# A change to a kernel

A Trainium2 kernel in Tile. Each change is traced through the code before it is run; then its result is given, and at the end why.

## The inputs

From the reference program:

~~~python
D_MODEL = 1024
BATCH = 1
SEQ = 256
DEPTH = 1
MEM_LEN = 256
HEAD_DIM = 64
N_HEADS = D_MODEL // HEAD_DIM
N_KV_GROUPS = 4
HEADS_PER_GROUP = N_HEADS // N_KV_GROUPS
CMP_BLOCK = 32
CMP_STRIDE = 16
SEL_BLOCK = 64
SEL_TOP_N = 16
WINDOW = 512
Q_BLOCK = 128
SEL_Q_CHUNK = 16
CONV_CH = D_MODEL
CONV_WIDTH = 31
X_HEADS = 4
X_HEAD_DIM = D_MODEL // X_HEADS
D_FF = int(math.ceil(8 * D_MODEL / 3 / 256)) * 256
REL_BUCKETS = 32
REL_MAX_DIST = 128
EPS = 1e-6
SPLIT_SIZES = (
    2 * CONV_CH,
    N_HEADS * HEAD_DIM,
    N_KV_GROUPS * HEAD_DIM,
    N_KV_GROUPS * HEAD_DIM,
    N_KV_GROUPS * HEAD_DIM,
    N_KV_GROUPS * HEAD_DIM,
    N_KV_GROUPS * HEAD_DIM,
    N_KV_GROUPS * HEAD_DIM,
    3 * N_HEADS,
    D_MODEL,
    D_MODEL,
)
N_IN = sum(SPLIT_SIZES)
SPLIT_POINTS = tuple(int(v) for v in np.cumsum(SPLIT_SIZES)[:-1])
D_MIX = D_MODEL
D_A = D_MIX // 2
D_B = D_MIX - D_A
A_GROUPS = 8
A_GROUP_DIM = D_A // A_GROUPS
CHUNK = 128
B_HEADS = 8
N_KEYS = 128
def setup_inputs(seed=0):
    out = dict(first_inputs(seed))
    for name, value in second_inputs(seed + 1).items():
        if name != "x":
            out[name + "_2"] = value
    return out
def setup_inputs(seed=0):
    import zlib
    import numpy as np
    out = dict(_drawn_inputs(seed))
    spreads = {}
    factors = {'norm_mix_g': 3.104,
     'conv_ln_g': 2.726,
     'norm_x_g': 6.649,
     'ln_v_g_2': 10.55,
     'ln_v_b_2': 9.861,
     'b_spatial_2': 10.412,
     'out_norm_a_g_2': 10.774,
     'out_norm_b_g_2': 10.305,
     'norm2_g_2': 9.936,
     'final_norm_g_2': 8.178,
     'conv_dw_b': 3.234,
     'conv_ln_b': 4.726,
     'norm_ffn_g': 4.305}
    for name, (base, spread) in spreads.items():
        noise = np.random.default_rng([zlib.crc32(name.encode()), seed]).standard_normal(out[name].shape)
        drawn = base * np.exp(spread * noise) if base else spread * noise
        out[name] = __import__('jax').numpy.asarray(drawn.astype(out[name].dtype))
    for name, factor in factors.items():
        out[name] = (out[name] * factor).astype(out[name].dtype)
    return out
~~~

## The kernel

This version passes the check below. Parts that the changes do not touch are left out, as marked.

~~~python
import math
from collections import deque
from contextlib import ExitStack
import numpy as np
import concourse.bass as bass
import concourse.tile as tile
from concourse import mybir
from concourse._compat import with_exitstack
from concourse.masks import make_identity
F32 = mybir.dt.float32
F32R = mybir.dt.float32r
U32 = mybir.dt.uint32
BF16 = mybir.dt.bfloat16
ACTF = mybir.ActivationFunctionType
# ... lines 15 to 17 left out
P = 128
S = 256
D = 1024
KK = D // P
DFF = 2816
EPS = 1e-6
NEG = -1e30
CW = 31
# ... lines 26 to 28 left out
class Stream:
    def __init__(self, nc, raws, pairs, chunks, plain):
        self.nc, self.free, self.pairs, self.chunks, self.plain = nc, list(raws), pairs, chunks, plain
        self.n_loaded = self.n_split = self.n_used = 0
        self.raw, self.parts, self.late = deque(), deque(), []
        self.ahead = len(pairs) - 1
        self.kept = self.retired = None
    def load(self):
        while self.free and self.n_loaded < len(self.chunks):
            src = self.chunks[self.n_loaded][1]
            buf = self.free.pop(0)
            n = src.shape[1]
            self.nc.sync.dma_start(out=buf[:, 0:n], in_=src)
            self.raw.append((buf, n))
            self.n_loaded += 1
    def release(self, buf):
        if buf is self.retired:
            self.retired = None
        else:
            self.free.append(buf)
# ... lines 49 to 54 left out
    def split(self, upto):
        while self.n_split < min(upto, len(self.chunks)):
            self.load()
            buf, n = self.raw.popleft()
            raw = buf[:, 0:n]
            if self.chunks[self.n_split][0] in self.plain:
                self.parts.append(raw)
                self.kept = buf
            else:
                pair = self.pairs.pop(0)
                self.pairs.append(pair)
                hi, lo = (t[:, 0:n] for t in pair)
                self.nc.scalar.copy(out=hi, in_=raw)
                self.nc.vector.tensor_tensor(out=lo, in0=raw, in1=hi.bitcast(F32), op=ALU.subtract)
                self.parts.append((hi, lo))
                self.release(buf)
                self.load()
            self.n_split += 1
    def give_back(self):
        self.release(self.kept)
        self.load()
    def add_pair(self, pair):
        self.pairs.insert(0, pair)
        self.ahead += 1
    def drop_pair(self, pair):
        self.pairs = [p for p in self.pairs if p is not pair]
        self.ahead -= 1
    def flush(self):
        late, self.late = self.late, []
        for f in late:
            f()
    def defer(self, f):
        self.late.append(f)
    def next(self, name, ahead=None):
        assert self.chunks[self.n_used][0] == name, (self.chunks[self.n_used][0], name)
        self.split(self.n_used + 1 + (self.ahead if ahead is None else ahead))
        self.n_used += 1
        self.flush()
        return self.parts.popleft()
def drive(g):
    return next(g, "end") != "end"
@with_exitstack
def tile_model(ctx: ExitStack, tc: tile.TileContext, I: dict, out: bass.AP, dbg=None):
    nc = tc.nc
    V, A, T = nc.vector, nc.scalar, nc.tensor
    ctx.enter_context(tc.manual_schedule())
    bg = deque()
    def run_bg(budget):
        while bg and budget > 0:
            cost, f = bg.popleft()
            f()
            budget -= cost
# ... lines 107 to 112 left out
    const = ctx.enter_context(tc.tile_pool(name="const", bufs=1))
    xnt_p = ctx.enter_context(tc.tile_pool(name="xnt", bufs=1))
# ... lines 115 to 118 left out
    def listed(*names):
        for nm in names:
            if isinstance(nm, tuple):
                nm, at = nm
                chunks.append((nm, I[nm][at]))
            elif len(I[nm].shape) == 2:
# ... lines 125 to 135 stand in the diff
    raws = fixed(const, 3, F32, "raw")
    dense = ctx.enter_context(ExitStack())
    par = dense.enter_context(tc.tile_pool(name="par", bufs=1))
    st = Stream(nc, raws, list(zip(his, los)), chunks, ("mem", "cmp_w1"))
    def mm_tile():
        return ps_mm.tile([P, 512], F32, tag="mm", name="mm")
    def tp_tile():
        return ps_tp.tile([P, 512], F32, tag="tp", name="tp")
    ident = const.tile([P, P], F32, name="ident")
    make_identity(nc, ident)
    expo = const.tile([P, 2], F32, name="expo")
    nc.gpsimd.memset(expo, -0.5)
    x_dram = tc.dram_tile([P, 2, D], F32, name="x_dram")
    def split3(hi, lo, src):
        A.copy(out=hi, in_=src)
        V.tensor_tensor(out=lo, in0=src, in1=hi.bitcast(F32), op=ALU.subtract)
# ... lines 152 to 173 left out
    def cols2(name, ah, al, evac, ahead=None):
        w = st.next(name, ahead)
        ps = mm_tile()
        form2(ps[:, 0:S], w, ah, al, 0)
        yield
        form2(ps[:, S:2 * S], w, ah, al, 1)
        st.defer(lambda: evac(ps))
        yield
    def cols1(name, ah, al, evac):
        pp = [mm_tile(), mm_tile()]
        for c in range(2):
            w = st.next(name)
            for tt in range(2):
                form1(pp[tt], w, ah, al, 4 * c, 4, tt, 0, 512, c == 0, c == 1)
                if c == 1:
                    st.defer(lambda tt=tt: evac(tt, pp[tt]))
                yield
# ... lines 191 to 197 stand in the diff
            for tt in range(2):
                for hf in range(2):
# ... lines 200 to 203 left out
        for tt in range(2):
            for hf in range(2):
# ... lines 206 to 220 stand in the diff
    def rms_scale(pool, dst, src, width, gain):
        junk = pool.tile([P, D], BF16, tag="junk", bufs=1, name="junk")
        ss = pool.tile([P, 1], F32, tag="ss", name="ss")
        A.activation(out=junk[:, 0:width], in_=src, func=ACTF.Square, accum_out=ss)
        rstd_of(ss, ss, 1.0 / width, 1)
        V.scalar_tensor_tensor(out=dst, in0=src, scalar=ss, in1=gain, op0=ALU.mult, op1=ALU.mult)
    def transpose_split(src, hh, hl, tt, by=None):
# ... lines 228 to 240 left out
    res = dense.enter_context(tc.tile_pool(name="res", bufs=1))
    ht_p = dense.enter_context(tc.tile_pool(name="ht", bufs=1))
    wk = dense.enter_context(tc.tile_pool(name="wk", bufs=2))
    def x_tile():
# ... lines 245 to 251 stand in the diff
        return t
    def new_ht():
        hh = ht_p.tile([P, KK, S], F32R, tag="hh", name="hh")
# ... lines 255 to 261 stand in the diff
            c = slice(hf * 512, (hf + 1) * 512)
# ... lines 263 to 283 stand in the diff
    cbias = m1.tile([P, 2, 16, 16], F32, name="cbias")
# ... lines 285 to 301 stand in the diff
    brev = []
    for n, tag in enumerate(("cacc", "qT")):
# ... lines 304 to 309 stand in the diff
    for n, nm in enumerate(("conv_dw_b", "conv_ln_g", "conv_ln_b")):
        nc.gpsimd.dma_start(out=cvec[:, n, :], in_=I[nm])
# ... lines 312 to 317 left out
    cw2 = m1.tile([64, 2, 64], F32, name="cw2")
    nc.gpsimd.dma_start(out=cw2, in_=I["cmp_w2"])
# ... lines 320 to 357 stand in the diff
    def conv_tap(j, w):
        V.scalar_tensor_tensor(out=cacc[:, j, :], in0=vpad[:, j, w:w + S], scalar=dww[:, j, w:w + 1],
# ... lines 360 to 366 stand in the diff
                for w in range(CW):
                    for i in (j - 1, j):
                        bg.append((0.4, (lambda i=i: conv_first(i)) if w == 0 else (lambda i=i, w=w: conv_tap(i, w))))
# ... lines 370 to 375 stand in the diff
    nsa = res.tile([P, 2, D], F32, tag="x", name="nsa")
    nsah = nsa.rearrange("p t (h d) -> p t h d", h=16)
    zkv = m1.tile([P, 2, 4, S], F32, tag="ynew", name="zkv")
# ... lines 379 to 385 stand in the diff
                nc.gpsimd.dma_start(out=zkv[0:64, n, g, :], in_=src)
                nc.gpsimd.dma_start(out=zkv[64:P, n, g, 0:S - 1], in_=src[:, 1:S])
        return evac
    for n in range(2):
        all_of(cols2("w_c", hh, hl, z_evac(n)), 1.2)
    qT = m1.tile([P, 8, S], F32, tag="qT", name="qT")
# ... lines 392 to 397 stand in the diff
    nc.gpsimd.memset(zs, 0.0)
    cw1 = st.next("cmp_w1").rearrange("p (n l e) -> p n l e", n=2, l=16)
    def compress():
# ... lines 401 to 410 left out
        w2d = m2.tile([P, 4, P], F32, tag="pT", name="w2d")[0:64, 0, :].rearrange("p (a d) -> p a d", a=2)
        V.tensor_copy(out=w2d, in_=bc(cw2[:, 0:1, :], [64, 2, 64]))
        ps = tp_tile()
        T.matmul(out=ps[:, 0:64], lhsT=w2d.rearrange("p a d -> p (a d)"),
                 rhs=zs[:, 0, :, :].rearrange("p g n -> p (g n)"), start=True, stop=True)
        V.tensor_copy(out=kcT.rearrange("p g n -> p (g n)"), in_=ps[:, 0:64])
        for hf in range(2):
            zr = m2.tile([P, 4, P], F32, tag="pT", name="zr")[0:64, 0, :].rearrange("p (h n) -> p h n", h=8)
# ... lines 419 to 422 left out
            V.tensor_tensor(out=vbd[:, hf, :, :], in0=bc(ps[:, 0:64].unsqueeze(1), [P, 8, 64]),
                            in1=bc(bd16.unsqueeze(2), [P, 8, 64]), op=ALU.mult)
# ... lines 425 to 431 stand in the diff
            o = ((g // 2) * 4 + r) * 16
            T.matmul(out=pss[g % 2][:, o:o + 16], lhsT=qT[po:po + 64, (g // 2) * 4 + r, tt * P:(tt + 1) * P],
                     rhs=kcT[po:po + 64, g, :], start=True, stop=True)
        sc = m2.tile([P, 512], F32, tag="sn", name="csc")[:, 0:256].rearrange("p (h n) -> p h n", h=16)
        for e in range(2):
            V.tensor_tensor(out=sc.rearrange("p (g e r) n -> p g e (r n)", g=2, e=2)[:, :, e],
                            in0=pss[e][:, 0:128].rearrange("p (g m) -> p g m", g=2),
                            in1=cbias[:, tt].rearrange("p (g e r) n -> p g e (r n)", g=2, e=2)[:, :, e], op=ALU.add)
        mx = m2.tile([P, 16], F32, tag="cmx", name="cmx")
        V.tensor_reduce(out=mx, in_=sc, axis=AX.X, op=ALU.max)
        V.tensor_tensor(out=sc, in0=sc, in1=bc(mx.unsqueeze(2), [P, 16, 16]), op=ALU.subtract)
        A.activation(out=sc, in_=sc, func=ACTF.Exp)
# ... lines 444 to 447 left out
        V.tensor_reduce(out=sm, in_=sc, axis=AX.X, op=ALU.add)
        V.tensor_scalar(out=sm, in0=sm, scalar1=1e-30, scalar2=None, op0=ALU.max)
        V.reciprocal(out=sm, in_=sm)
# ... lines 451 to 464 stand in the diff
    vsw = m1.tile([P, 2, 2, S], F32, name="vsw")
    cp = compress()
    for _ in cols1("w_v", hh, hl, lambda tt, ps: A.copy(out=vsw[:, tt, :, :].rearrange("p b n -> p (b n)"), in_=ps)):
# ... lines 468 to 471 left out
    for tt in range(2):
        ps = mm_tile()
# ... lines 474 to 479 left out
        A.activation(out=gate[:, tt, :], in_=ps[:, 0:48], func=ACTF.Sigmoid)
# ... lines 481 to 483 left out
    def attention():
        jobs = [(g, tt, r) for g in range(4) for tt in (1, 0) for r in range(4)]
        state = {}
        def scores(job):
# ... lines 488 to 492 left out
                     rhs=ksw[po:po + 64, g // 2, :, 0:n], start=True, stop=True)
            if r == 0:
# ... lines 495 to 501 stand in the diff
                                       op0=ALU.add, op1=ALU.min, accum_out=mx[:, br:br + 1])
                A.activation(out=pr[:, br, 0:n], in_=sn[:, br, 0:n], func=ACTF.Exp, scale=-1.0,
                             bias=mx[:, br:br + 1], accum_out=state["sums"][:, r, br:br + 1])
            return job, pr, state["sums"]
        def transposed(job, pr, sums):
            g, tt, r = job
            nk = tt + 1
            tps = tp_tile()
            for br in range(2):
                for c in range(nk):
                    o = (br * nk + c) * P
                    T.transpose(out=tps[:, o:o + P], in_=pr[:, br, c * P:(c + 1) * P], identity=ident)
            pT = m2.tile([P, 4, P], F32, tag="pT", name="pT").rearrange("p c q -> p (c q)")[:, 0:2 * nk * P]
            A.copy(out=pT, in_=tps[:, 0:2 * nk * P])
            return job, pT.rearrange("p (b c q) -> p b c q", b=2, c=nk), sums
        def values(job, pv, sums):
# ... lines 518 to 526 left out
            if r == 3:
# ... lines 528 to 531 left out
                tmp = m2.tile([P, 4, 2, 64], F32, tag="sn", name="pvs")
                V.tensor_tensor(out=tmp.rearrange("p h b d -> p (h b) d"), in0=acc.rearrange("p h b d -> p (h b) d"),
                                in1=bc(cf.rearrange("p h b -> p (h b)").unsqueeze(2), [P, 8, 64]), op=ALU.mult)
# ... lines 535 to 570 stand in the diff
    sq = m1.tile([P, 4096], F32, tag="bias", name="sq")[:, 0:2048].rearrange("p (j t) -> p j t", j=KK)
    gens = [cols1("w_g", hh, hl, gate_evac(n)) for n in range(2)]
    mps = tp_tile()
    mm3(mps[:, 0:S], [(ones_c, cacc[:, j, :]) for j in range(KK)])
    V.tensor_tensor(out=cacc, in0=cacc, in1=bc(mps[:, 0:S].unsqueeze(1), [P, KK, S]), op=ALU.subtract)
    A.activation(out=sq, in_=cacc, func=ACTF.Square)
    all_of(gens[0])
    vps = tp_tile()
    for tt in range(2):
        mm3(vps[:, tt:tt + 1], [(sq[:, j, tt * P:(tt + 1) * P], ones_c[:, 0:1]) for j in range(KK)])
    crs = m1.tile([P, 2], F32, name="crs")
    rstd_of(crs, vps[:, 0:2], 1.0, 2)
    dg = m1.tile([P, 2, P], F32, name="cdiag")
    for tt in range(2):
        V.tensor_scalar(out=dg[:, tt, :], in0=ident, scalar1=crs[:, tt:tt + 1], scalar2=float(D), op0=ALU.mult, op1=ALU.mult)
    drive(gens[1])
    rps = tp_tile()
    T.matmul(out=rps[:, 0:S], lhsT=ones_c, rhs=dg.rearrange("p t q -> p (t q)"), start=True, stop=True)
    V.tensor_tensor(out=cacc, in0=cacc, in1=bc(rps[:, 0:S].unsqueeze(1), [P, KK, S]), op=ALU.mult)
    for j in range(KK):
        A.activation(out=cacc[:, j, :], in_=cacc[:, j, :], func=ACTF.Silu, scale=cvec[:, 1, j:j + 1], bias=cvec[:, 2, j:j + 1])
    ch = m1.tile([P, KK, S], F32R, tag="vpad", name="ch")
    cl = m1.tile([P, KK, S], F32R, tag="qT", name="cl")
# ... lines 594 to 597 left out
    def conv_evac(tt, hf, ps):
        c = slice(hf * 512, (hf + 1) * 512)
# ... lines 600 to 607 stand in the diff
    mix.close()
    ext = dense.enter_context(tc.tile_pool(name="ext", bufs=1))
# ... lines 610 to 612 left out
    xa1 = xat.enter_context(tc.tile_pool(name="xa1", bufs=1))
    xa2 = xat.enter_context(tc.tile_pool(name="xa2", bufs=2))
# ... lines 615 to 621 stand in the diff
    ol_ = xa1.tile([P, KK, S], F32R, name="xol")
    xq = {}
    def x_query(h):
        w = st.next("xq_w")
        ps = tp_tile()
# ... lines 627 to 629 left out
        A.activation(out=t.rearrange("p c t -> p (c t)"), in_=ps, func=ACTF.Copy, scale=1.0 / 16)
# ... lines 631 to 633 left out
        ps = tp_tile()
        sv = ps.rearrange("p (t m) -> p t m", t=2)
        for tt in range(2):
            mm3(sv[:, tt, :], [(q[:, c, tt * P:(tt + 1) * P], xk[:, 2 * h + c, :]) for c in range(2)])
        mx = xa2.tile([P, 2], F32, tag="xmx", name="xmx")
        V.tensor_reduce(out=mx, in_=sv, axis=AX.X, op=ALU.max, negate=True)
        pr = xa2.tile([P, 2, S], F32, tag="xpr", name="xpr")
        sm = xa2.tile([P, 2], F32, tag="xsm", name="xsm")
        for tt in range(2):
            A.activation(out=pr[:, tt, :], in_=sv[:, tt, :], func=ACTF.Exp, bias=mx[:, tt:tt + 1], accum_out=sm[:, tt:tt + 1])
        V.reciprocal(out=sm, in_=sm)
        for tt in range(2):
# ... lines 646 to 648 left out
        tps = tp_tile()
        tv = tps.rearrange("p (c t q) -> p c t q", c=2, t=2)
        for tt in range(2):
            for c in range(2):
                T.transpose(out=tv[:, c, tt, :], in_=pr[:, tt, c * P:(c + 1) * P], identity=ident)
        pT = xa2.tile([P, 2, S], F32, tag="xpT", name="xpT")
        A.copy(out=pT.rearrange("p c q -> p (c q)"), in_=tps)
        return pT
    def x_values(h, pT):
        ops = tp_tile()
# ... lines 659 to 662 left out
    xo = [[mm_tile() for _ in range(2)] for _ in range(2)]
    def x_out(c):
        w = st.next("xo_w")
        for tt in range(2):
# ... lines 667 to 670 left out
    for h in range(4):
        pr = x_scores(h)
# ... lines 673 to 676 left out
        pT = x_transposed(pr)
        x_values(h, pT)
# ... lines 679 to 689 stand in the diff
    f1 = ffn.enter_context(tc.tile_pool(name="f1", bufs=1))
    f2 = ffn.enter_context(tc.tile_pool(name="f2", bufs=2))
    fh = f1.tile([P, DFF // P, S], F32R, name="fh")
    fl_ = f1.tile([P, DFF // P, S], F32R, name="fl")
    def ffn_evac(j):
        def evac(ps):
            hid = f2.tile([P, S], F32, tag="hid", name="hid")
            A.activation(out=hid, in_=ps[:, 0:S], func=ACTF.Silu)
            V.tensor_tensor(out=hid, in0=hid, in1=ps[:, S:2 * S], op=ALU.mult)
            split3(fh[:, j, :], fl_[:, j, :], hid)
# ... lines 700 to 702 left out
    g_f = f1.tile([P, D], F32, name="g_f")
    A.dma_start(out=g_f, in_=I["final_norm_g"].partition_broadcast(P))
# ... lines 705 to 720 stand in the diff
    s1 = b2.enter_context(tc.tile_pool(name="s1", bufs=1))
    s2 = b2.enter_context(tc.tile_pool(name="s2", bufs=2))
    mixo = s1.tile([P, 2, D], F32, name="mixo")
# ... lines 724 to 731 left out
    gv512 = s1.tile([P, 4, 512], F32, name="gv512")
    for n, nm in enumerate(("ln_v_g_2", "ln_v_b_2", "out_norm_a_g_2", "out_norm_b_g_2")):
        nc.gpsimd.dma_start(out=gv512[:, n, :], in_=I[nm].partition_broadcast(P))
    dqT = res.tile([P, 2, 4, S], F32, tag="xk", name="dqT")
# ... lines 736 to 741 stand in the diff
            A.activation(out=src.rearrange("p h a d -> p (h a d)"), in_=ps, func=ACTF.Copy, scale=0.125 if n == 0 else 1.0)
            dst = s2.tile([P, 8, 2, 32], F32, tag="rdst", name="rdst")
# ... lines 744 to 765 left out
        for _ in cols1("w_qkv_2", hh, hl, rope_evac(n)):
# ... lines 767 to 770 left out
    for _ in cols1("w_qkv_2", hh, hl, lambda tt, ps: A.copy(out=dv[:, tt, :], in_=ps)):
# ... lines 772 to 776 left out
    def dilated():
        jobs = [(tt, h) for tt in range(2) for h in range(8)]
# ... lines 779 to 794 left out
        def transposed(job, pr, sums):
            tps = tp_tile()
            for c in range(2):
                T.transpose(out=tps[:, c * P:(c + 1) * P], in_=pr[:, c * P:(c + 1) * P], identity=ident)
            pT = s2.tile([P, 2, P], F32, tag="dpT", name="dpT")
            A.copy(out=pT.rearrange("p c q -> p (c q)"), in_=tps[:, 0:256])
            return job, pT, sums
        def values(job, pT, sums):
            tt, h = job
            if h == 0:
                state["pv"] = ps_pv.tile([P, 8, 64], F32, tag="pv", name="pv")
            mm3(state["pv"][:, h, :], [(pT[:, c, :], dv[:, c, h * 64:(h + 1) * 64]) for c in range(2)])
            if h == 7:
                V.reciprocal(out=sums, in_=sums)
                V.tensor_tensor(out=bout[:, tt, :].rearrange("p (h d) -> p h d", h=8), in0=state["pv"],
                                in1=bc(sums.unsqueeze(2), [P, 8, 64]), op=ALU.mult)
                rms_scale(wk, mixo[:, tt, 512:], bout[:, tt, :], 512, gv512[:, 3, :])
        p1 = p2 = None
        for job in jobs + [None, None]:
            p0 = scores(job) if job else None
            q1 = transposed(*p1) if p1 else None
            if p2:
# ... lines 817 to 838 stand in the diff
            pv = ps.rearrange("p (g n d) -> p g n d", g=4, n=2)
            for g in range(4):
                gg = 4 * c + g
                T.matmul(out=pv[:, g, :, :], lhsT=wsT[:, gg, :], rhs=vn[:, :, gg * 64:(gg + 1) * 64], start=True, stop=True)
            for tt in range(2):
# ... lines 844 to 860 stand in the diff
    for tt in range(2):
        transpose_split(mixo[:, tt, :], yh, yl, tt)
    xnh = xnt_p.tile([P, 2, KK, S], F32R, tag="xnt", name="xnt")
# ... lines 864 to 870 stand in the diff
    dense.close()
    peer = ctx.enter_context(tc.tile_pool(name="peer", bufs=1))
    skT = peer.tile([P, 2, P], F32, name="skT")
    A.dma_start(out=skT, in_=I["sub_keys_2"])
    iota_f = peer.tile([P, P], F32, name="iota_f")
    A.dma_start(out=iota_f, in_=I["c_iota"])
# ... lines 877 to 903 left out
        def evac(ps):
            qts[h] = scr2[:, 6144 + (h % 2) * 512:6144 + (h % 2 + 1) * 512]
            A.copy(out=qts[h], in_=ps)
# ... lines 907 to 910 left out
        for tt in range(2):
# ... lines 912 to 914 left out
        def evac():
            A.copy(out=sco[:, :, h, :, :], in_=sps.rearrange("p (t a k) -> p t a k", t=2, a=2))
            to_dbg(f"s{h}", sco[:, :, h, :, :])
            for tt in range(2):
                for a in range(2):
                    topk(v16[:, tt, h, a, :], i16u[:, tt, h, a, :], sco[:, tt, h, a, :], 0.26)
        st.defer(evac)
    for h in range(8):
        for n, _ in enumerate(cols2("w_query_2", xh, xl, query_evac(h))):
# ... lines 924 to 967 left out
        V.tensor_tensor(out=s_[:, 0], in0=bc(iota_f.unsqueeze(1), [P, 4, P]),
                        in1=bc(idxT[:, 0, t0:t0 + 4].unsqueeze(2), [P, 4, P]), op=ALU.is_equal)
# ... lines 970 to 978 left out
        ps = tp_tile()
# ... lines 980 to 985 left out
        V.tensor_tensor(out=o[:, :, 0:there], in0=o[:, :, 0:there], in1=pv[:, :, 0:there], op=ALU.mult)
# ... lines 987 to 989 left out
        def evac():
            pv = ps.rearrange("p (i t) -> p i t", i=2)
            o = act[:, 2 * c:2 * c + 2, :]
            if n_t == 0:
                A.activation(out=o.rearrange("p i t -> p (i t)"), in_=ps, func=ACTF.Gelu_apprx_tanh)
                return
            if n_t < S:
                A.activation(out=o[:, :, n_t:], in_=pv[:, :, n_t:], func=ACTF.Gelu_apprx_tanh)
            A.activation(out=pv[:, :, 0:n_t], in_=pv[:, :, 0:n_t], func=ACTF.Gelu_apprx_tanh)
            V.tensor_tensor(out=o[:, :, 0:n_t], in0=o[:, :, 0:n_t], in1=pv[:, :, 0:n_t], op=ALU.mult)
# ... lines 1000 to 1007 left out
        for b, ps in [(b, weigh_products(b)) for b in todo]:
            weigh_act(b, ps, 2 * c)
        weighed = made
        ps = mm_tile()
# ... lines 1012 to 1045 left out
    wring = xnt_p.tile([P, 4, 2, 2, S], F32R, tag="xnt", name="wring")
    pp = [[mm_tile() for _ in range(2)] for _ in range(2)]
# ... lines 1048 to 1056 left out
        for tt in range(2):
# ... lines 1058 to 1062 left out
    junk = fin[:, 3072:4096]
    ss = fin[:, 4096:4098]
    nc.gpsimd.dma_start(out=x2, in_=x_dram)
    nc.gpsimd.dma_start(out=gf, in_=I["final_norm_g_2"].partition_broadcast(P))
    for tt in range(2):
        for hf in range(2):
            o = x2[:, tt, hf * 512:(hf + 1) * 512]
            V.tensor_tensor(out=o, in0=o, in1=pp[tt][hf], op=ALU.add)
        A.activation(out=junk, in_=x2[:, tt, :], func=ACTF.Square, accum_out=ss[:, tt:tt + 1])
        rstd_of(ss[:, tt:tt + 1], ss[:, tt:tt + 1], 1.0 / D, 1)
        V.scalar_tensor_tensor(out=x2[:, tt, :], in0=x2[:, tt, :], scalar=ss[:, tt:tt + 1], in1=gf, op0=ALU.mult, op1=ALU.mult)
# ... lines 1074 to 1102 left out
        "c_neg": np.tile(np.where(dist < 0, NEG, 0.0).astype(f), (16, 1)),
# ... lines 1104 to 1114 left out
    u, q, kc, vc, ks, vs, kw, vw, gates, g_conv, g_attn = [w[:, s:e] for s, e in zip(cut[:-1], cut[1:])]
# ... lines 1116 to 1160 left out
    for nm in ("norm_mix_g", "norm_x_g", "norm_ffn_g", "norm1_g_2", "norm2_g_2", "ln_v_g_2", "ln_v_b_2",
               "out_norm_a_g_2", "out_norm_b_g_2"):
# ... lines 1163 to 1178 left out
~~~

## The check

Each version is built for the chip and then run in the instruction-level simulator with its race detector on. The run must end, and the outputs must be finite and agree with the reference within bounds. A version can fail by a data race, a semaphore race, a deadlock, NaN or inf, wrong values, a read of memory that it has not written, or a refusal by the build. The simulator fills memory that was never written with NaN and refuses most reads of bytes that still belong to an earlier tile. Tile gives a tile its slot at its first write; tiles of one tag take their slots in the order in which the code first writes them, while other ready work may be reordered; a deadlock over slots is found when the kernel is built.

## Change 1, to the kernel above

~~~diff
--- before.py
+++ after.py
@@ -125,11 +125,11 @@
                 chunks.append((nm, I[nm]))
             else:
                 chunks.extend((nm, I[nm][c]) for c in range(I[nm].shape[0]))
-    listed("mem", ("xkv_k", 0), ("xkv_k", 1), "w_u", "w_k", "w_c", "w_q", "cmp_w1", "w_v", "w_gates",
-           "xkv_v", ("w_g", 4), ("w_g", 5), ("w_g", 6), ("w_g", 7),
-           ("w_g", 0), ("w_g", 1), ("w_g", 2), ("w_g", 3), "conv_pw_w", ("xkv_k", 2), "w_out", ("xkv_k", 3),
-           "xq_w", "xo_w",
-           "ffn_in_w", "ffn_out_w", "w_qkv_2", "w_uv_2", "w_out_2", "w_query_2", "expert_u_2", "expert_v_2")
+    listed("w_u", "w_k", "w_c", "w_q", "mem", "cmp_w1", "w_v", "w_gates",
+           ("xkv_k", 0), ("xkv_k", 1), ("xkv_k", 2), "xkv_v", ("w_g", 4), ("w_g", 5), ("w_g", 6), ("w_g", 7),
+           ("w_g", 0), ("w_g", 1), ("w_g", 2), ("w_g", 3), "conv_pw_w", "w_out", ("xkv_k", 3),
+           "xq_w", "xo_w", "ffn_in_w", "ffn_out_w", ("w_uv_2", 0), ("w_uv_2", 1), "w_qkv_2", ("w_uv_2", 2), ("w_uv_2", 3),
+           "w_out_2", "w_query_2", "expert_u_2", "expert_v_2")
     def fixed(pool, n, dt, name):
         return [pool.tile([P, CF], dt, name=f"{name}{k}") for k in range(n)]
     his, los = fixed(const, 2, F32R, "hi"), fixed(const, 2, F32R, "lo")
@@ -191,7 +191,22 @@
     def all_of(g, budget=0.0):
         for _ in g:
             run_bg(budget)
-    def rows_c(name, n_chunks, ah, al, evac, done=None, mid=None):
+    def finish(pp, evac, root=None, turn=None, mid=None):
+        for tt in range(2):
+            for hf in range(2):
+                evac(tt, hf, pp[tt][hf])
+            if root is not None:
+                root(tt)
+            if tt == 0 and st.ahead < 2:
+                st.split(st.n_used + 1)
+        if mid is not None:
+            mid()
+        if turn is not None:
+            turn(0)
+            turn(1)
+        st.split(st.n_used + st.ahead)
+        st.flush()
+    def rows_c(name, n_chunks, ah, al, **ends):
         pp = [[mm_tile() for _ in range(2)] for _ in range(2)]
         for c in range(n_chunks - 2):
             w = st.next(name)
@@ -206,15 +221,7 @@
                 form1(pp[tt][hf], w0, ah, al, 2 * c, 2, tt, hf * 512, 512, c == 0, False)
             for hf in range(2):
                 form1(pp[tt][hf], w1, ah, al, 2 * c + 2, 2, tt, hf * 512, 512, False, True)
-        for tt in range(2):
-            for hf in range(2):
-                evac(tt, hf, pp[tt][hf])
-            if done is not None:
-                done(tt)
-            if mid is not None and tt == 0:
-                mid()
-        st.split(st.n_used + 1)
-        st.flush()
+        finish(pp, **ends)
     def rstd_of(dst, ss, scale, n):
         V.tensor_scalar(out=dst, in0=ss, scalar1=scale, scalar2=EPS, op0=ALU.mult, op1=ALU.add)
         nc.gpsimd.tensor_tensor(out=dst, in0=dst, in1=bc(expo[:, 0:1], [P, n]), op=ALU.pow)
@@ -245,7 +252,8 @@
         return res.tile([P, 2, D], F32, tag="x", name="x")
     x = x_tile()
     for tt in range(2):
-        A.dma_start(out=x[:, tt, :], in_=I["x"][tt * P:(tt + 1) * P, :])
+        nc.sync.dma_start(out=x[:, tt, :], in_=I["x"][tt * P:(tt + 1) * P, :])
+    st.load()
     def gain_tile(name):
         t = par.tile([P, D], F32, tag="gain", bufs=1, name="gain")
         A.dma_start(out=t, in_=I[name].partition_broadcast(P))
@@ -255,7 +263,7 @@
         hl = ht_p.tile([P, KK, S], F32R, tag="hl", name="hl")
         return hh, hl
     def norm_steps(src, gain, hh, hl, xg):
-        ss = {}
+        ss, dg = {}, {}
         def half(tt, hf):
             if hf == 0:
                 ss[tt] = wk.tile([P, 2], F32, tag="ss2", name="ss2")
@@ -263,21 +271,22 @@
             junk = wk.tile([P, 512], BF16, tag="junk2", name="junk2")
             A.activation(out=junk, in_=src[:, tt, c], func=ACTF.Square, accum_out=ss[tt][:, hf:hf + 1])
             V.tensor_tensor(out=xg[:, tt, c], in0=src[:, tt, c], in1=gain[:, c], op=ALU.mult)
-        def done(tt):
+        def root(tt):
             r = wk.tile([P, 1], F32, tag="rs1", name="rs1")
             V.tensor_scalar(out=r, in0=ss[tt][:, 0:1], scalar1=ss[tt][:, 1:2], scalar2=D * EPS, op0=ALU.add, op1=ALU.add)
             nc.gpsimd.tensor_tensor(out=r, in0=r, in1=expo[:, 0:1], op=ALU.pow)
-            dg = wk.tile([P, P], F32, tag="diag", name="diag")
-            V.tensor_scalar(out=dg, in0=ident, scalar1=r, scalar2=32.0, op0=ALU.mult, op1=ALU.mult)
-            transpose_split(xg[:, tt, :], hh, hl, tt, by=dg)
-        return half, done
+            dg[tt] = wk.tile([P, P], F32, tag="diag", name="diag")
+            V.tensor_scalar(out=dg[tt], in0=ident, scalar1=r, scalar2=32.0, op0=ALU.mult, op1=ALU.mult)
+        def turn(tt):
+            transpose_split(xg[:, tt, :], hh, hl, tt, by=dg[tt])
+        return half, root, turn
     def residual_norm(x, gain, hh, hl, xg):
-        half, done = norm_steps(x, gain, hh, hl, xg)
+        half, root, turn = norm_steps(x, gain, hh, hl, xg)
         def evac(tt, hf, ps):
             o = x[:, tt, hf * 512:(hf + 1) * 512]
             V.tensor_tensor(out=o, in0=o, in1=ps, op=ALU.add)
             half(tt, hf)
-        return evac, done
+        return dict(evac=evac, root=root, turn=turn)
     mix = dense.enter_context(ExitStack())
     m1 = mix.enter_context(tc.tile_pool(name="m1", bufs=1))
     bias = m1.tile([P, 16, S], F32, tag="bias", name="bias")
@@ -285,17 +294,25 @@
     early = ExitStack()
     e1 = early.enter_context(tc.tile_pool(name="e1", bufs=1))
     rb = e1.tile([32, 16], F32, name="rb")
-    nc.gpsimd.dma_start(out=rb, in_=I["rel_bias"])
     oneh = e1.tile([32, 512], F32, name="oneh")
-    nc.gpsimd.dma_start(out=oneh, in_=I["c_bucket"])
     brow = e1.tile([16, 512], F32, name="brow")
-    nc.gpsimd.dma_start(out=brow, in_=I["c_neg"])
     flip = e1.tile([P, P], F32, name="flip")
-    nc.gpsimd.dma_start(out=flip, in_=I["c_flip"])
-    st.split(1)
+    gain = gain_tile("norm_mix_g")
+    for t, nm in ((rb, "rel_bias"), (oneh, "c_bucket"), (brow, "c_neg"), (flip, "c_flip")):
+        A.dma_start(out=t, in_=I[nm])
+    hh, hl = new_ht()
+    xg = m1.tile([P, 2, D], F32, tag="ynew", name="xg")
+    half, root, turn = norm_steps(x, gain, hh, hl, xg)
+    for tt in range(2):
+        half(tt, 0)
+        half(tt, 1)
+        root(tt)
     b_ps = tp_tile()
     T.matmul(out=b_ps[0:16, :], lhsT=rb, rhs=oneh, start=True, stop=True)
     V.tensor_tensor(out=brow, in0=b_ps[0:16, :], in1=brow, op=ALU.add)
+    turn(0)
+    turn(1)
+    st.split(1)
     b_dram = tc.dram_tile([16, 512], F32, name="b_dram")
     nc.gpsimd.dma_start(out=b_dram, in_=brow)
     b_ap = b_dram[:, :]
@@ -304,6 +321,8 @@
         t = m1.tile([P, 8, S], F32, tag=tag, name="brev")
         nc.gpsimd.dma_start(out=t, in_=bass.AP(tensor=b_ap.tensor, offset=b_ap.offset + n * 8 * 512, ap=[[1, P], [512, 8], [1, S]]))
         brev.append(t)
+    vpad = m1.tile([P, KK, CW - 1 + S], F32, tag="vpad", name="vpad")
+    nc.gpsimd.memset(vpad[:, :, 0:CW - 1], 0.0)
     dww = m1.tile([P, KK, CW], F32, name="dww")
     nc.gpsimd.dma_start(out=dww, in_=I["conv_dw_w"])
     cvec = m1.tile([P, 3, KK], F32, name="cvec")
@@ -320,38 +339,12 @@
     ones_c = m1.tile([P, P], F32, name="ones_c")
     nc.gpsimd.memset(ones_c, 1.0 / D)
     nc.gpsimd.memset(cbias, NEG)
-    hh, hl = new_ht()
-    xg = m1.tile([P, 2, D], F32, tag="ynew", name="xg")
-    half, done = norm_steps(x, gain_tile("norm_mix_g"), hh, hl, xg)
-    for tt in range(2):
-        half(tt, 0)
-        half(tt, 1)
-        done(tt)
-    memhl = xnt_p.tile([P, 2, KK, S], F32R, tag="xnt", name="memhl")
-    memh, meml = memhl[:, 0], memhl[:, 1]
-    xk = res.tile([P, 8, S], F32, tag="xk", name="xk")
-    xv = res.tile([P, 2, D], F32, tag="xv", name="xv")
-    split3(memh, meml, st.next("mem", 0).rearrange("p (k t) -> p k t", k=KK))
-    st.give_back()
-    def mem_keys(c, ahead=None):
-        return cols2("xkv_k", memh, meml,
-                     lambda ps: A.copy(out=xk[:, 2 * c:2 * c + 2, :].rearrange("p c t -> p (c t)"), in_=ps), ahead)
-    def mem_values_evac(n):
-        return lambda tt, ps: A.copy(out=xv[:, tt, n * 512:(n + 1) * 512], in_=ps)
-    all_of(mem_keys(0))
-    for n in range(2):
+    def bias_flip(n):
         for c in range(4):
             ps = tp_tile()
             T.matmul(out=ps, lhsT=flip, rhs=brev[n][:, 2 * c:2 * c + 2, :].rearrange("p h k -> p (h k)"), start=True, stop=True)
             A.copy(out=bias[:, 8 * n + 2 * c:8 * n + 2 * c + 2, :].rearrange("p h k -> p (h k)"), in_=ps)
-    nc.gpsimd.tensor_copy(out=cbias[:, 0, :, 0:7], in_=bias[:, :, 159::16])
-    nc.gpsimd.tensor_copy(out=cbias[:, 1, :, 0:15], in_=bias[:, :, 31::16])
-    early.close()
-    m2 = mix.enter_context(tc.tile_pool(name="m2", bufs=2))
-    all_of(mem_keys(1))
-    vpad = m1.tile([P, KK, CW - 1 + S], F32, tag="vpad", name="vpad")
-    nc.gpsimd.memset(vpad[:, :, 0:CW - 1], 0.0)
-    cacc = m1.tile([P, KK, S], F32, tag="cacc", name="cacc")
+    cacc = None
     def conv_first(j):
         V.tensor_scalar(out=cacc[:, j, :], in0=vpad[:, j, 0:S], scalar1=dww[:, j, 0:1],
                         scalar2=cvec[:, 0, j:j + 1], op0=ALU.mult, op1=ALU.add)
@@ -360,7 +353,7 @@
                                in1=cacc[:, j, :], op0=ALU.mult, op1=ALU.add)
     def glu_evac(j):
         def evac(ps):
-            sg = m2.tile([P, 2 * S], F32, tag="sn", name="sg")[:, 0:S]
+            sg = wk.tile([P, S], F32, tag="sg", name="sg")
             A.activation(out=sg, in_=ps[:, S:2 * S], func=ACTF.Sigmoid)
             V.tensor_tensor(out=vpad[:, j, CW - 1:], in0=ps[:, 0:S], in1=sg, op=ALU.mult)
             if j % 2:
@@ -370,6 +363,14 @@
         return evac
     for j in range(KK):
         all_of(cols2("w_u", hh, hl, glu_evac(j)), 1.2)
+        if j == 1:
+            bias_flip(0)
+            bias_flip(1)
+            nc.gpsimd.tensor_copy(out=cbias[:, 0, :, 0:7], in_=bias[:, :, 159::16])
+            nc.gpsimd.tensor_copy(out=cbias[:, 1, :, 0:15], in_=bias[:, :, 31::16])
+            early.close()
+            m2 = mix.enter_context(tc.tile_pool(name="m2", bufs=2))
+            cacc = m1.tile([P, KK, S], F32, tag="cacc", name="cacc")
     ksw = m1.tile([P, 2, 2, S], F32, name="ksw")
     for br in range(2):
         all_of(cols2("w_k", hh, hl, lambda ps, br=br: A.copy(out=ksw[:, :, br, :], in_=ps.rearrange("p (g t) -> p g t", g=2))), 1.2)
@@ -379,7 +380,7 @@
     nc.gpsimd.memset(zkv[64:P, :, :, S - 1:S], 0.0)
     def z_evac(n):
         def evac(ps):
-            kc = m2.tile([P, 2, S], F32, tag="pr", name="kc")
+            kc = m2.tile([P, 2, S], F32, tag="pr", bufs=3, name="kc")
             A.copy(out=kc.rearrange("p g t -> p (g t)"), in_=ps)
             for g in range(4):
                 src = kc[(g % 2) * 64:(g % 2) * 64 + 64, g // 2, :]
@@ -392,6 +393,17 @@
     for c in range(4):
         all_of(cols2("w_q", hh, hl, lambda ps, c=c: A.activation(
             out=qT[:, 2 * c:2 * c + 2, :].rearrange("p c t -> p (c t)"), in_=ps, func=ACTF.Copy, scale=0.125)), 1.2)
+    memhl = xnt_p.tile([P, 2, KK, S], F32R, tag="xnt", name="memhl")
+    memh, meml = memhl[:, 0], memhl[:, 1]
+    xk = res.tile([P, 8, S], F32, tag="xk", name="xk")
+    xv = res.tile([P, 2, D], F32, tag="xv", name="xv")
+    split3(memh, meml, st.next("mem").rearrange("p (k t) -> p k t", k=KK))
+    st.give_back()
+    def mem_keys(c, ahead=None):
+        return cols2("xkv_k", memh, meml,
+                     lambda ps: A.copy(out=xk[:, 2 * c:2 * c + 2, :].rearrange("p c t -> p (c t)"), in_=ps), ahead)
+    def mem_values_evac(n):
+        return lambda tt, ps: A.copy(out=xv[:, tt, n * 512:(n + 1) * 512], in_=ps)
     kcT = m1.tile([P, 4, 16], F32, name="kcT")
     vbd = m1.tile([P, 2, 8, 64], F32, name="vbd")
     zs = m1.tile([64, 2, 4, 16], F32, name="zs")
@@ -425,7 +437,7 @@
         yield
     gate = m1.tile([P, 2, 48], F32, name="gate")
     def cmp_attention(tt):
-        pss = [tp_tile(), tp_tile()]
+        pss = [mm_tile(), mm_tile()]
         for h in range(16):
             g, r = h // 4, h % 4
             po = (g % 2) * 64
@@ -451,14 +463,14 @@
         V.tensor_tensor(out=sm, in0=sm, in1=gate[:, tt, 0:16], op=ALU.mult)
         V.tensor_tensor(out=sc, in0=sc, in1=bc(sm.unsqueeze(2), [P, 16, 16]), op=ALU.mult)
         yield
-        tps = tp_tile()
+        tps = mm_tile()
         for hf in range(2):
             T.transpose(out=tps[:, hf * P:(hf + 1) * P], in_=sc[:, 8 * hf:8 * hf + 8, :].rearrange("p h n -> p (h n)"), identity=ident)
         pT = m2.tile([P, 4, P], F32, tag="pT", name="cpT")[:, 0:2, :]
         A.copy(out=pT.rearrange("p a q -> p (a q)"), in_=tps[:, 0:256])
         yield
         for hf in range(2):
-            ops = tp_tile()
+            ops = mm_tile()
             T.matmul(out=ops, lhsT=pT[:, hf, :], rhs=vbd[:, hf, :, :].rearrange("p h d -> p (h d)"), start=True, stop=True)
             A.copy(out=nsa[:, tt, 512 * hf:512 * (hf + 1)], in_=ops)
         yield
@@ -495,7 +507,7 @@
                 state["sums"] = m2.tile([P, 4, 2], F32, tag="sums", bufs=3, name="sums")
             sn = m2.tile([P, 2, S], F32, tag="sn", name="sn")
             mx = m2.tile([P, 2], F32, tag="mx", name="mx")
-            pr = m2.tile([P, 2, S], F32, tag="pr", name="pr")
+            pr = m2.tile([P, 2, S], F32, tag="pr", bufs=3, name="pr")
             b = bias[:, 4 * g + r, (1 - tt) * P:S]
             for br in range(2):
                 V.tensor_tensor_reduce(out=sn[:, br, 0:n], in0=sv[:, br, :], in1=b, scale=-1.0, scalar=3e38,
@@ -535,36 +547,39 @@
                 o = nsah[:, tt, 4 * g:4 * g + 4, :]
                 for br in range(2):
                     V.tensor_tensor(out=o, in0=o, in1=tmp[:, :, br, :], op=ALU.add)
-        p1 = p2 = None
-        for job in jobs + [None, None]:
-            p0 = scores(job) if job else None
-            q1 = transposed(*p1) if p1 else None
-            if p2:
-                values(*p2)
-            p1, p2 = p0, q1
+        scored, turned = deque(), deque()
+        for n in range(len(jobs) + 3):
+            if n >= 2 and scored:
+                turned.append(transposed(*scored.popleft()))
+            if n >= 3 and len(turned) > (n < len(jobs) + 2):
+                values(*turned.popleft())
+            if n < len(jobs):
+                scored.append(scores(jobs[n]))
             yield
     ysq = m1.tile([P, 2048], F32, tag="ynew", name="y")
     y = ysq.rearrange("p (t d) -> p t d", t=2)
     def gate_evac(n):
         return lambda tt, ps: A.activation(out=y[:, tt, n * 512:(n + 1) * 512], in_=ps, func=ACTF.Sigmoid)
     def fillers():
+        for c in range(3):
+            yield from mem_keys(c)
         for n in range(2):
             yield from cols1("xkv_v", memh, meml, mem_values_evac(n))
         for n in range(2):
-            yield from cols1("w_g", hh, hl, gate_evac(n))
+            yield from cols1("w_g", hh, hl, lambda tt, ps, n=n: A.copy(out=y[:, tt, n * 512:(n + 1) * 512], in_=ps))
     fl = fillers()
-    for tt in range(2):
-        for _ in cmp_attention(tt):
-            drive(fl)
-            run_bg(1.2)
+    cms = [cmp_attention(0), cmp_attention(1)]
     n = 0
     for _ in attention():
-        if n % 2 == 1:
+        if n % 3 != 2:
             drive(fl)
-        run_bg(1.2)
+        if n < 8:
+            drive(cms[n % 2])
+        run_bg(1.3)
         n += 1
     while drive(fl):
-        run_bg(1.2)
+        run_bg(1.3)
+    A.activation(out=y, in_=y, func=ACTF.Sigmoid)
     st.flush()
     V.tensor_tensor(out=nsa, in0=nsa, in1=y, op=ALU.mult)
     run_bg(1e9)
@@ -600,8 +615,7 @@
         V.tensor_tensor(out=y[:, tt, c], in0=y[:, tt, c], in1=ps, op=ALU.mult)
         V.tensor_tensor(out=y[:, tt, c], in0=y[:, tt, c], in1=nsa[:, tt, c], op=ALU.add)
     yh, yl = new_ht()
-    rows_c("conv_pw_w", 4, ch, cl, conv_evac, done=lambda tt: transpose_split(y[:, tt, :], yh, yl, tt),
-           mid=lambda: all_of(mem_keys(2, 0)))
+    rows_c("conv_pw_w", 4, ch, cl, evac=conv_evac, turn=lambda tt: transpose_split(y[:, tt, :], yh, yl, tt))
     to_dbg("y", y)
     x = x_tile()
     nc.gpsimd.dma_start(out=x, in_=I["x"].rearrange("(t p) d -> p t d", p=P))
@@ -615,7 +629,7 @@
     xg = xa1.tile([P, 2, D], F32, name="xg")
     nh = xa1.tile([P, KK, S], F32R, name="xnh")
     nl = xa1.tile([P, KK, S], F32R, name="xnl")
-    rows_c("w_out", 4, yh, yl, *residual_norm(x, gain_tile("norm_x_g"), nh, nl, xg), mid=lambda: all_of(mem_keys(3, 0)))
+    rows_c("w_out", 4, yh, yl, **residual_norm(x, gain_tile("norm_x_g"), nh, nl, xg), mid=lambda: all_of(mem_keys(3, 0)))
     hh, hl = nh, nl
     to_dbg("x1", x)
     oh_ = xa1.tile([P, KK, S], F32R, name="xoh")
@@ -679,11 +693,7 @@
     x_out(3)
     gain = gain_tile("norm_ffn_g")
     hh, hl = new_ht()
-    evac, done = residual_norm(x, gain, hh, hl, xg)
-    for tt in range(2):
-        for hf in range(2):
-            evac(tt, hf, xo[tt][hf])
-        done(tt)
+    finish(xo, **residual_norm(x, gain, hh, hl, xg))
     to_dbg("x2", x)
     xat.close()
     ffn = dense.enter_context(ExitStack())
@@ -705,16 +715,36 @@
     g_1 = gain_tile("norm1_g_2")
     xg = f1.tile([P, 2, D], F32, name="xg")
     hh, hl = new_ht()
-    half, done = norm_steps(x, g_1, hh, hl, xg)
-    def add_evac(tt, hf, ps):
-        o = x[:, tt, hf * 512:(hf + 1) * 512]
-        V.tensor_tensor(out=o, in0=o, in1=ps, op=ALU.add)
-    def two_norms(tt):
-        rms_scale(wk, x[:, tt, :], x[:, tt, :], D, g_f)
-        for hf in range(2):
-            half(tt, hf)
-        done(tt)
-    rows_c("ffn_out_w", DFF // 256, fh, fl_, add_evac, done=two_norms)
+    xg1 = f1.tile([P, 2, D], F32, name="xg1")
+    ssq, dgs, r1s = {}, {}, {}
+    def evac4(tt, hf, ps):
+        c = slice(hf * 512, (hf + 1) * 512)
+        V.tensor_tensor(out=x[:, tt, c], in0=x[:, tt, c], in1=ps, op=ALU.add)
+        if hf == 0:
+            ssq[tt] = wk.tile([P, 2, 2], F32, tag="ssq", name="ssq")
+        V.tensor_tensor(out=xg1[:, tt, c], in0=x[:, tt, c], in1=g_f[:, c], op=ALU.mult)
+        for k, src in enumerate((x, xg1)):
+            junk = wk.tile([P, 512], BF16, tag="junk2", name="junk2")
+            A.activation(out=junk, in_=src[:, tt, c], func=ACTF.Square, accum_out=ssq[tt][:, k, hf:hf + 1])
+        V.tensor_tensor(out=xg[:, tt, c], in0=xg1[:, tt, c], in1=g_1[:, c], op=ALU.mult)
+    def root4(tt):
+        sq_ = ssq[tt]
+        r1 = wk.tile([P, 1], F32, tag="rs1", name="rs1")
+        r2 = wk.tile([P, 1], F32, tag="rs2", name="rs2")
+        V.tensor_scalar(out=r1, in0=sq_[:, 0, 0:1], scalar1=sq_[:, 0, 1:2], scalar2=1.0 / D, op0=ALU.add, op1=ALU.mult)
+        V.tensor_scalar(out=r1, in0=r1, scalar1=EPS, scalar2=None, op0=ALU.add)
+        nc.gpsimd.tensor_tensor(out=r1, in0=r1, in1=expo[:, 0:1], op=ALU.pow)
+        V.tensor_scalar(out=r2, in0=sq_[:, 1, 0:1], scalar1=sq_[:, 1, 1:2], scalar2=r1, op0=ALU.add, op1=ALU.mult)
+        V.tensor_scalar(out=r2, in0=r2, scalar1=r1, scalar2=1.0 / D, op0=ALU.mult, op1=ALU.mult)
+        V.tensor_scalar(out=r2, in0=r2, scalar1=EPS, scalar2=None, op0=ALU.add)
+        nc.gpsimd.tensor_tensor(out=r2, in0=r2, in1=expo[:, 0:1], op=ALU.pow)
+        dgs[tt] = wk.tile([P, P], F32, tag="diag", name="diag")
+        V.tensor_scalar(out=dgs[tt], in0=ident, scalar1=r1, scalar2=r2, op0=ALU.mult, op1=ALU.mult)
+        r1s[tt] = r1
+    def turn4(tt):
+        transpose_split(xg[:, tt, :], hh, hl, tt, by=dgs[tt])
+        V.tensor_scalar(out=x[:, tt, :], in0=xg1[:, tt, :], scalar1=r1s[tt], scalar2=None, op0=ALU.mult)
+    rows_c("ffn_out_w", DFF // 256, fh, fl_, evac=evac4, root=root4, turn=turn4)
     to_dbg("x4", x)
     ffn.close()
     b2 = dense.enter_context(ExitStack())
@@ -736,6 +766,20 @@
     dv = s1.tile([P, 2, 512], F32, name="dv")
     aout = s1.tile([P, 2, 512], F32, name="aout")
     bout = s1.tile([P, 2, 512], F32, name="bout")
+    ug = s1.tile([P, 2, 512], F32, name="ug")
+    vn = s1.tile([P, 2, 512], F32, name="vn")
+    def v_evac(tt, ps):
+        A.activation(out=vn[:, tt, :], in_=ps, func=ACTF.Gelu_apprx_tanh)
+        stt = s2.tile([P, 6], F32, tag="bst", name="bst")
+        V.bn_stats(out=stt, in_=vn[:, tt, :])
+        mv = s2.tile([P, 2], F32, tag="bmv", name="bmv")
+        V.bn_aggr(out=mv, in_=stt)
+        rs = s2.tile([P, 1], F32, tag="brs", name="brs")
+        rstd_of(rs, mv[:, 1:2], 1.0, 1)
+        V.tensor_scalar(out=vn[:, tt, :], in0=vn[:, tt, :], scalar1=mv[:, 0:1], scalar2=rs, op0=ALU.subtract, op1=ALU.mult)
+        V.tensor_tensor(out=vn[:, tt, :], in0=vn[:, tt, :], in1=gv512[:, 0, :], op=ALU.mult)
+        V.tensor_tensor(out=vn[:, tt, :], in0=vn[:, tt, :], in1=gv512[:, 1, :], op=ALU.add)
+    all_of(cols1("w_uv_2", hh, hl, v_evac))
     def rope_evac(n):
         def evac(tt, ps):
             src = s2.tile([P, 8, 2, 32], F32, tag="rsrc", name="rsrc")
@@ -817,22 +861,8 @@
                 values(*p2)
             p1, p2 = p0, q1
             yield
-    ug = s1.tile([P, 2, 512], F32, name="ug")
-    vn = s1.tile([P, 2, 512], F32, name="vn")
-    def v_evac(tt, ps):
-        A.activation(out=vn[:, tt, :], in_=ps, func=ACTF.Gelu_apprx_tanh)
-        stt = s2.tile([P, 6], F32, tag="bst", name="bst")
-        V.bn_stats(out=stt, in_=vn[:, tt, :])
-        mv = s2.tile([P, 2], F32, tag="bmv", name="bmv")
-        V.bn_aggr(out=mv, in_=stt)
-        rs = s2.tile([P, 1], F32, tag="brs", name="brs")
-        rstd_of(rs, mv[:, 1:2], 1.0, 1)
-        V.tensor_scalar(out=vn[:, tt, :], in0=vn[:, tt, :], scalar1=mv[:, 0:1], scalar2=rs, op0=ALU.subtract, op1=ALU.mult)
-        V.tensor_tensor(out=vn[:, tt, :], in0=vn[:, tt, :], in1=gv512[:, 0, :], op=ALU.mult)
-        V.tensor_tensor(out=vn[:, tt, :], in0=vn[:, tt, :], in1=gv512[:, 1, :], op=ALU.add)
     def gating():
-        yield from cols1("w_uv_2", hh, hl, v_evac)
-        yield from cols1("w_uv_2", hh, hl, lambda tt, ps: A.activation(out=ug[:, tt, :], in_=ps, func=ACTF.Gelu_apprx_tanh))
+        yield from cols1("w_uv_2", hh, hl, lambda tt, ps: A.copy(out=ug[:, tt, :], in_=ps))
         st.flush()
         for c in range(2):
             ps = mm_tile()
@@ -844,17 +874,18 @@
                 o = aout[:, tt, c * 256:(c + 1) * 256].rearrange("p (g d) -> p g d", g=4)
                 V.tensor_tensor(out=o, in0=pv[:, :, tt, :], in1=bc(bsT[:, 4 * c:4 * c + 4].unsqueeze(2), [P, 4, 64]), op=ALU.add)
             yield
-        for tt in range(2):
-            V.tensor_tensor(out=aout[:, tt, :], in0=aout[:, tt, :], in1=ug[:, tt, :], op=ALU.mult)
-            rms_scale(wk, mixo[:, tt, 0:512], aout[:, tt, :], 512, gv512[:, 2, :])
     gt = gating()
     n = 0
     for _ in dilated():
         n += 1
-        if n % 3 != 0 or n < 6:
+        if n % 3 == 2:
             drive(gt)
     while drive(gt):
         pass
+    for tt in range(2):
+        A.activation(out=ug[:, tt, :], in_=ug[:, tt, :], func=ACTF.Gelu_apprx_tanh)
+        V.tensor_tensor(out=aout[:, tt, :], in0=aout[:, tt, :], in1=ug[:, tt, :], op=ALU.mult)
+        rms_scale(wk, mixo[:, tt, 0:512], aout[:, tt, :], 512, gv512[:, 2, :])
     to_dbg("a_out", aout)
     to_dbg("b_out", bout)
     yh, yl = new_ht()
@@ -864,7 +895,7 @@
     xh, xl = xnh[:, 0], xnh[:, 1]
     xg = res.tile([P, 2, D], F32, tag="xv", name="xg")
     st.drop_pair(pair_x)
-    rows_c("w_out_2", 4, yh, yl, *residual_norm(x, gain_tile("norm2_g_2"), xh, xl, xg))
+    rows_c("w_out_2", 4, yh, yl, **residual_norm(x, gain_tile("norm2_g_2"), xh, xl, xg))
     to_dbg("x5", x)
     A.dma_start(out=x_dram, in_=x)
     b2.close()
~~~

### Trace

1. The hunks in order.
   - Chunk list: `mem` moves from first to between `w_q` and `cmp_w1`; `xkv_k` and `w_uv_2` are reordered.
   - `rows_c` gets its tail from a new `finish` (evac, root, mid, turn, split, flush).
   - `x` loads on `nc.sync`, then `st.load()`.
   - `norm_steps` is split into `half`, `root`, `turn`, keeping `dg[tt]` in tag `diag`.
   - Early tables load from the scalar queue; the first norm comes before the bias build; `vpad` is created earlier.
   - The bias flip, `early.close()`, `m2` and `cacc` move into the `w_u` loop at `j == 1`; `sg` moves to `wk`.
   - `pr` gets three buffers.
   - The `mem` block moves after `w_q`, and `st.next("mem", 0)` becomes `st.next("mem")`.
   - `cmp_attention` uses `mm` PSUM tiles and is interleaved with attention; the attention pipeline becomes deques; `y` receives raw copies and one later Sigmoid.
   - The ffn output gets `evac4`, `root4`, `turn4` and `xg1`.
   - `ug`, `vn` and `v_evac` move earlier; the gelu of `ug` moves after `dilated`.

2. Chunk names against use. Does the assert in `next` hold? Uses run `w_u` in 8 trips, `w_k` 2, `w_c` 2, `w_q` 4, then `mem` (index 16), `cmp_w1` (17), `w_v`, `w_gates`, then `fillers`: `mem_keys(0..2)`, `xkv_v`, `w_g`. Next come `gens`, `conv_pw_w`, `w_out`, `mem_keys(3, 0)` as `mid`, `xq_w`. The list has the same order. In block two, `w_uv_2` 0 and 1 are used by `all_of(cols1("w_uv_2", ...))`, then `w_qkv_2`, then `gating`. The names agree.

3. The new first norm and bias build. `half(tt, 0)` writes `ss[tt]` column 0 and `xg`, `half(tt, 1)` column 1, and `root` reads both. `turn` uses `dg[tt]`, and `diag` in `wk` has two buffers, so both diagonals live at once. `brow` is filled by DMA before the add into it. These close.

4. The moved `cacc`. Can a deferred evac use `cacc` while it is `None`? `conv_first` reads the enclosing name when run. `glu_evac(1)` queues taps only under `if j % 2`, and it is a deferred call flushed at the next `next`, that is for j = 2. By then the `j == 1` block has bound `cacc`. Its tag was held by `brev[0]`, whose last reader is `bias_flip(0)`, written before. This closes.

5. The stream at `mem`. `his, los = fixed(const, 2, ...)` gives two pairs, so `self.ahead = len(pairs) - 1` is 1; no printed line before this point calls `add_pair`. Three raw buffers exist: X, Y, Z. `plain` is `("mem", "cmp_w1")`, and for a plain chunk `split` appends the raw buffer itself to `parts` and sets `self.kept = buf`, without a release. Only one `kept` exists. Two plain chunks are now adjacent. Can both be split before the first is given back?

6. By hand. The last `w_q` call has n_used = 15 and calls `split(17)`. That splits chunk 16, `mem`, in buffer X: `parts` gets X and `kept = X`. Buffers Y and Z hold chunks 17 (`cmp_w1`) and 18 (first of `w_v`). Then `st.next("mem")` has n_used = 16 and `ahead` None, so `split(18)`. n_split is 17, so chunk 17 is taken: `buf` is Y, the name is in `plain`, `parts.append(raw)`, `kept = Y`. `next` returns X's slice to `split3`, which is correct for `memh` and `meml`.

7. Then `st.give_back()` runs `self.release(self.kept)` with `kept = Y`. Is Y protected by `retired`? It starts as `None`; the printed lines set nothing else, so `self.free.append(Y)` runs. The following `self.load()` finds Y free and n_loaded = 19, and issues `nc.sync.dma_start(out=Y[:, 0:n], in_=src)` for chunk 19, the second `w_v` chunk. X stays out of `free`.

8. Next, `cw1 = st.next("cmp_w1")` pops Y's slice as `cw1`. In program order Y has already been written with `w_v` data. `compress` is driven later and takes its compression weights from `cw1`. Is this a race rather than a wrong value? Tile orders accesses by program order, so the DMA into Y is ordered and the matmuls see the bytes of a later chunk. These are written memory and finite, so neither a NaN fill nor an ownership refusal arises. The old code passed 0 and had a split chunk after `mem`, so `kept` was X there.

9. Does the damage grow? Chunk 19 is split from Y during the `w_v` loop and `release(Y)` follows, after which Y carries further chunks under a `cw1` still to be read if `compress` is not finished. The call that gives back `cmp_w1` lies in left-out lines; if it is there it releases Y again, so Y could be listed twice and one chunk load over another. That part is not needed. The certain part is that `kcT` and `vbd` come from the wrong weights, and `cmp_attention` writes its result into `nsa`, which feeds the output.

10. Remaining places. In `cmp_attention`, the two generators get four drives each in `n < 8`: `cms[1]` at n = 1, 3, 5, 7. The first `nsa` accumulation, job 3 (tt = 1), runs at n = 6. With the three printed yields the `nsa` copy falls at n = 5, ahead of it; lines 444 to 447 are left out and could add a yield, so this is left open. The late Sigmoid covers all of `y` after the filler copies are flushed: `drive(fl)` ends, but the last evac of `cols1` is deferred, and `A.activation(out=y, ...)` precedes `st.flush()`. Is the last `w_g` evac still pending then? In `cols1` the defer for tt = 1 precedes its yield and only the next `next` or `flush` runs it. For n = 1, c = 1, both evacs are deferred after the last `next`, so they run at `st.flush()`, after the Sigmoid. Half of `y`, columns 512 to 1023, would then be first written after the Sigmoid reads it.

11. Correcting the weight of step 10: is there a flush between? The `while drive(fl)` loop only calls `run_bg`; `attention` prints no flush, and `drive` is a plain `next`. The left-out lines do not fall inside this span of the hunk. So the Sigmoid reads columns 512 to 1023 of the `ynew` slot before any write under name `y`. That is a read of bytes still belonging to `zkv`, the earlier tile of the tag, or never written under `y`.

12. Ranking. Two faults are certain on the printed lines. The wrong compression weights yield finite values that only the final comparison finds. The Sigmoid over `y` reads a half that `y` has not yet written; the simulator stops there, before any comparison. The forecast is a refused read of another tile's bytes, with wrong values as the alternative.

Verdict before the run: it reads memory that it has not written, or goes out of bounds (chance of passing: 3 in 100).

### Result

The version deadlocked.

~~~text
DeadlockException: Deadlock detected!
Tile sn_1579 (needed by I-1582, InstCustomDveAnt from kernel.py::513) is waiting for a slot of tag 'sn' (without tag= or offset=, a tile's tag is its name) of pool 'm2' (bufs=2); all of that tag's slots are held by csc_1497, csc_1559.
If the tiles on a line above must be live at the same time, raise bufs= for their tag or give some of them another tag.
  line 1206, in kernel: with tile.TileContext(nc) as tc:
~~~

## Trying a fix

`sn_1579`, first written by I-1582, finds both `sn` slots of `m2` held by `csc_1497` and `csc_1559`. `drive(cms[n % 2])` opens one `csc` at n = 0 and the other at n = 1. Each is read again after a yield, from n = 2 on, but `scores(jobs[2])` needs `sn` first. Driving `cms[1]` to its end, then `cms[0]`, leaves one slot free without more space, and fills `nsa` for tt = 1 before its accumulation at n = 6. In the tag `pT`, `transposed` needs a second slot before `values` frees the first, while `cpT` crosses a yield; that yield goes. Steps 6 to 8 and 11 hold: `mem` needs lookahead 0, and the flush must precede the Sigmoid.

~~~diff
--- before.py
+++ after.py
@@ -398,5 +398,5 @@
     xk = res.tile([P, 8, S], F32, tag="xk", name="xk")
     xv = res.tile([P, 2, D], F32, tag="xv", name="xv")
-    split3(memh, meml, st.next("mem").rearrange("p (k t) -> p k t", k=KK))
+    split3(memh, meml, st.next("mem", 0).rearrange("p (k t) -> p k t", k=KK))
     st.give_back()
     def mem_keys(c, ahead=None):
@@ -469,5 +469,4 @@
         pT = m2.tile([P, 4, P], F32, tag="pT", name="cpT")[:, 0:2, :]
         A.copy(out=pT.rearrange("p a q -> p (a q)"), in_=tps[:, 0:256])
-        yield
         for hf in range(2):
             ops = mm_tile()
@@ -575,11 +574,11 @@
             drive(fl)
         if n < 8:
-            drive(cms[n % 2])
+            drive(cms[1 - n // 4])
         run_bg(1.3)
         n += 1
     while drive(fl):
         run_bg(1.3)
+    st.flush()
     A.activation(out=y, in_=y, func=ACTF.Sigmoid)
-    st.flush()
     V.tensor_tensor(out=nsa, in0=nsa, in1=y, op=ALU.mult)
     run_bg(1e9)
~~~

At most one `csc` is live, so every `sn` or `pvs` tile finds the other slot, and `cpT` is used up within one drive beside a single live `pT`. Four drives each still finish the generators if the left-out lines hold at most one yield. The stream gives back the buffer of `mem`, and `y` is whole before its Sigmoid. No space is added. The remaining risk is a hidden fault in the ffn tail, the space of `xg1`, or the `mm` slots. Chance of passing: 77 in 100.

The patched version passed the check.

The run confirms that the four edits together pass the check; the patched version was not run on a chip. The patch cures the deadlock. It gives up the overlap of the two `cmp_attention` generators and the step between the `cpT` copy and its matmuls. That generator's left-out lines were not seen, so the count of its drives rests on them. The edits for `cpT`, `mem` and the Sigmoid were not tested alone, so they rest on the reading of the code and no run shows which of them is needed.

## Why change 1 failed

The message names the two tiles that hold the slots. The rule behind it: two slots cannot serve two live tiles and a third request when the reads that free them depend on work that comes later in the written order on the same engine as the request, an order that `manual_schedule()` likely keeps. Before the change `for _ in cmp_attention(tt)` ran each generator to its end before any scores, so the tiles that it kept across a `yield` never met those of attention.

On a chip. The build stops while the instructions are being ordered, so no program exists and nothing reaches a chip.

The trace in hindsight. Step 10 went wrong. It took up "the two generators get four drives each in `n < 8`" but tested only the order of the `nsa` writes. It never counted slots of the tags that the interleaved code shares. The uses of `tag="sn"` for `csc` and for the `sn` of `scores`, and the two buffers, were printed, so a list of first writes and last reads for n = 0, 1 and 2 would have shown both slots held.

Step 12 ranked a simulator refusal first, although a deadlock over slots is found when the kernel is built, before any run.

The two named faults stand in the code, though no run reached them. Steps 6 to 8 hold: the single `kept` is overwritten and the buffer of `cmp_w1` is freed early. On the Sigmoid, steps 10 and 11 end right: it precedes `st.flush()`, although step 10 first says that the filler copies are flushed before it. Their outcomes were not run. The patched version passes 0 at `mem` and moves `st.flush()` ahead of the Sigmoid. It also settles the `nsa` order left open in step 10: `cmp_attention(1)` takes n = 0 to 3, ahead of the first accumulation at n = 6.

To carry over. When a change interleaves generators that used to run one after another, list the first writes of every tag they share, with each tile's last read relative to the yields, and compare the live count with `bufs`.
